# A change to a kernel

A Trainium2 kernel in raw Bass. Each change is traced through the code before it is run; then its result is given, and at the end why.

## The inputs

From the reference program:

~~~python
D_MODEL = 2048
BATCH = 1
SEQ = 256
DEPTH = 1
DEC_BATCH = 8
DEC_SEQ = 16
PAST_LEN = 256
CHUNK = 64
D_POOL = D_MODEL // 4
POOL_WINDOWS = (2, 4, 8, 16)
N_POOL_GROUPS = len(POOL_WINDOWS)
POOL_GROUP = D_POOL // N_POOL_GROUPS
POOL_HIST = max(POOL_WINDOWS) - 1
D_ATTN = D_MODEL - D_POOL
HEAD_DIM = 64
V_DIM = 2 * HEAD_DIM
N_HEADS = D_ATTN // V_DIM
ROT_DIM = HEAD_DIM // 4
ROPE_THETA = 500000.0
Q_BLOCK = 128
D_IN = D_POOL + 3 * D_ATTN
PEER_HEADS = 8
N_KEYS = 128
N_EXPERTS = N_KEYS * N_KEYS
D_KEY = 256
D_HALF = D_KEY // 2
PEER_TOPK = 16
PEER_BLOCK = 128
EPS = 1e-6
kernel_name = "hybrid_pool_diffattn_peer_stream_step"
_drawn_inputs = setup_inputs
def setup_inputs(seed: int = 0) -> dict:
    key = jax.random.key(seed)
    ks = jax.random.split(key, 24)
    f32 = jnp.float32
    nrm = lambda k, shp: jax.random.normal(k, shp, f32)
    return {
        "x_prompt": nrm(ks[0], (BATCH, SEQ, D_MODEL)),
        "x_sample": nrm(ks[1], (DEC_BATCH, DEC_SEQ, D_MODEL)),
        "cache_k": nrm(ks[2], (DEPTH, DEC_BATCH, PAST_LEN, N_HEADS, 2, HEAD_DIM)),
        "cache_v": nrm(ks[3], (DEPTH, DEC_BATCH, PAST_LEN, N_HEADS, V_DIM)),
        "state_pool": nrm(ks[4], (DEPTH, DEC_BATCH, POOL_HIST, D_POOL)),
        "norm1_g": 1.0 + 0.02 * nrm(ks[5], (DEPTH, D_MODEL)),
        "w_in": nrm(ks[6], (DEPTH, D_MODEL, D_IN)) * D_MODEL ** -0.5,
        "w_pool": nrm(ks[7], (DEPTH, N_POOL_GROUPS, POOL_GROUP, POOL_GROUP)) * POOL_GROUP ** -0.5,
        "pool_scale": 1.0 + 0.02 * nrm(ks[8], (DEPTH, D_POOL)),
        "q_norm_g": 1.0 + 0.02 * nrm(ks[9], (DEPTH, HEAD_DIM)),
        "k_norm_g": 1.0 + 0.02 * nrm(ks[10], (DEPTH, HEAD_DIM)),
        "lambda_q1": 0.1 * nrm(ks[11], (DEPTH, HEAD_DIM)),
        "lambda_k1": 0.1 * nrm(ks[12], (DEPTH, HEAD_DIM)),
        "lambda_q2": 0.1 * nrm(ks[13], (DEPTH, HEAD_DIM)),
        "lambda_k2": 0.1 * nrm(ks[14], (DEPTH, HEAD_DIM)),
        "subln_g": 1.0 + 0.02 * nrm(ks[15], (DEPTH, V_DIM)),
        "w_out": nrm(ks[16], (DEPTH, D_MODEL, D_MODEL)) * D_MODEL ** -0.5,
        "norm2_g": 1.0 + 0.02 * nrm(ks[17], (DEPTH, D_MODEL)),
        "w_pq": nrm(ks[18], (DEPTH, D_MODEL, PEER_HEADS * D_KEY)) * D_MODEL ** -0.5,
        "sub_keys": nrm(ks[19], (DEPTH, 2, N_KEYS, D_HALF)) * D_HALF ** -0.5,
        "u_tab": nrm(ks[20], (DEPTH, N_EXPERTS, D_MODEL)) * D_MODEL ** -0.5,
        "v_tab": nrm(ks[21], (DEPTH, N_EXPERTS, D_MODEL)) * PEER_HEADS ** -0.5,
    }
def setup_inputs(seed=0):
    import zlib
    import numpy as np
    out = dict(_drawn_inputs(seed))
    spreads = {}
    factors = {'pool_scale': 50.08, 'q_norm_g': 2.983, 'subln_g': 36.058, 'norm2_g': 19.117}
    for name, (base, spread) in spreads.items():
        noise = np.random.default_rng([zlib.crc32(name.encode()), seed]).standard_normal(out[name].shape)
        drawn = base * np.exp(spread * noise) if base else spread * noise
        out[name] = __import__('jax').numpy.asarray(drawn.astype(out[name].dtype))
    for name, factor in factors.items():
        out[name] = (out[name] * factor).astype(out[name].dtype)
    return out
~~~

## The kernel

This version passes the check below. Parts that the changes do not touch are left out, as marked.

~~~python
import math
from contextlib import ExitStack
import numpy as np
import concourse.bass as bass
from concourse import mybir
P = 128
D = 2048
KC = D // P
SEQ, DEC_B, DEC_S, PAST = 256, 8, 16, 256
NT = (SEQ + DEC_B * DEC_S) // P
T = NT * P
DPOOL, DATT, HEADS, HD, VD = 512, 1536, 12, 64, 128
NG = 3
HG = HEADS // NG
# ... lines 15 to 19 left out
QS = HD ** -0.5
NEG = -3.0e38
W = 512
KQ = 4
TB = 16
NTB = T // TB
N_WIN, N_WOUT, N_WPQ = 40, 16, 16
BASE_POOL = 36
BASE_WOUT = N_WIN
BASE_WPQ = BASE_WOUT + N_WOUT
BASE_U = BASE_WPQ + N_WPQ
BASE_V = BASE_U + P
N_PARTS = 18
U_ROUTE = NT * N_PARTS
# ... lines 34 to 39 stand in the diff
    c = np.zeros((P, C_END), np.float32)
    c[:, C_ID:C_ID + P] = np.eye(P, dtype=np.float32)
    c[:, C_IOTA:C_IOTA + P] = np.arange(P, dtype=np.float32)
    inv = np.float32(500000.0) ** (-np.arange(0, 16, 2, dtype=np.float32) / np.float32(16))
    pos = np.concatenate([np.arange(SEQ), PAST + np.arange(P) % DEC_S]).astype(np.float32)
    ang = (pos[:, None] * inv[None, :].astype(np.float32)).astype(np.float32)
    rope = np.stack([np.cos(ang), np.sin(ang)], 1).astype(np.float32)
    c[:, C_ROPE:C_PM] = rope.reshape(NT, P, 16).transpose(1, 0, 2).reshape(P, 48)
# ... lines 48 to 59 left out
def hybrid_layer(nc, I, O):
    F32, F32R, U32 = mybir.dt.float32, mybir.dt.float32r, mybir.dt.uint32
    ALU, ACT, AX = mybir.AluOpType, mybir.ActivationFunctionType, mybir.AxisListType
    ds = bass.ds
    ctx = ExitStack()
    with ctx:
# ... lines 66 to 69 left out
        def at(name, kb, shape, dt=F32):
            return nc.alloc_sbuf_tensor_at(name, shape, dt, offset=base + int(kb * KB))
        xTh = at("xT_hi", 0, [P, KC, T], F32R)
        xTl = at("xT_lo", 24, [P, KC, T], F32R)
        ringH = at("ring_hi", 48, [P, 2, D], F32R)
        ringL = at("ring_lo", 64, [P, 2, D], F32R)
        raw = at("raw", 80, [P, 2, D])
# ... lines 77 to 79 left out
        MX, WK = 101.5, 149.5
        mixTh = at("mixT_hi", MX, [P, KC, T], F32R)
        mixTl = at("mixT_lo", MX + 24, [P, KC, T], F32R)
        gqk = prm[:, 0:128].rearrange("p (c d) -> p c d", c=2)
        pscale = prm[:, 128:132]
        subg = prm[:, 132:133]
# ... lines 86 to 103 left out
        xin = at("x_tiles", WK, [P, NT, D])
        gbc = at("norm_gain", WK + 24, [P, D])
        junk = at("squares", WK + 32, [P, D])
        xs = at("x_normed", WK + 40, [P, 2, D])
        qk = at("qk", WK, [P, 2, NT, GW])
        vs = at("v_new", WK + 12, [P, NT, GW])
# ... lines 110 to 118 left out
        Ps = at("p_sample", WK + 50, [P, 384])
        Ms = at("combine", WK + 51.5, [P, P])
        wTs = at("wT_sample", WK + 52, [P, 3, P])
        qcur = at("q_blockdiag", WK + 53.5, [P, HG, 32])
# ... lines 123 to 135 stand in the diff
        keyT = at("keysT", MX + 30, [P, 2, P])
        keyr = at("keys_raw", MX + 31, [P, 2, P])
        rT = at("route_T", WK + 48, [P, 3, T])
        onesA = at("onehot_a", WK + 40, [P, 2, 4, P])
# ... lines 140 to 150 left out
        route = at("route", MX + 43, [P, NT, 3, PH * TOPK])
        bst = at("route_stats", WK + 54, [P, 2, PH])
        gsb = at("g_block", WK + 24, [P, 2, P, TB])
        uT = at("u_turned", MX + 24, [P, 2, D])
        aout = at("gelu_out", MX + 40, [P, 2, T])
        zero = at("zeros", WK + 55.5, [P, W])
        gt = at("g_tile", MX, [P, 2, NTB, 8 * TB])
        at_ = at("a_tile", MX + 24, [P, 2, 2, T])
        wt = at("w_tile", MX + 30, [P, 2, 2, T])
        psum = ctx.enter_context(nc.psum_tensor("banks", [P, 8, 512], F32))
        bank = [psum[:, i, :] for i in range(8)]
        pS = [psum[:, 1:3, 0:P], psum[:, 1:3, P:3 * P]]
        Gd = nc.dram_tensor("g_dense", (NTB, P, P * TB), F32, kind="Internal").ap()
        Ad = nc.dram_tensor("a_dense", (P, P, T), F32, kind="Internal").ap()
        names = {}
        def sem(n):
            names[n] = ctx.enter_context(nc.semaphore(n))
            return names[n]
        S_const = sem("s_const")
        x_in = [sem(f"x_in{i}") for i in range(NT)]
        g_in1, g_in2 = sem("gain1_in"), sem("gain2_in")
        raw_ready = [sem("raw_ready0"), sem("raw_ready1")]
        hi_done, lo_done, split_used = sem("hi_done"), sem("lo_done"), sem("split_used")
        n_rt, xs_ready, tr_ready, tr_hi, tr_free = (sem(x) for x in ("n_rt", "xs_ready", "tr_ready", "tr_hi", "tr_free"))
        n_sq = sem("n_sq")
        lam_a, lam_b, lam_c = sem("lam_sums"), sem("lam_exp"), sem("lam_ready")
        proj_ready, proj_free = sem("proj_ready"), sem("proj_free")
        q_sq, q_ss, q_rt, qk_ready = sem("q_sq"), sem("q_ss"), sem("q_rt"), sem("qk_ready")
        kv_stored = sem("kv_stored")
        sT, sTe = sem("s_T"), sem("s_Te")
        p_tr, p_qkT, p_S, p_mx, p_exp, p_W, p_WT, p_WTe, p_o, p_oe = (sem("p_" + x) for x in "tr qkT S mx exp W WT WTe o oe".split())
        kc_in = [sem("k_cache_in0"), sem("k_cache_in1")]
        vc_in = [sem("v_cache_in0"), sem("v_cache_in1")]
        s_q, s_kt, s_kTe, s_S, s_mx, s_exp, s_M, s_w, s_we, s_o, s_oe = (sem("s_" + x) for x in "q kt kTe S mx exp M w we o oe".split())
        o_sq, o_ss, o_rt, o_n, o_t, o_hi, o_lo = (sem("o_" + x) for x in "sq ss rt n t hi lo".split())
        pl_in, pl_zero, pl_tr, pl_up, pl_d, pl_mm, pl_hi, pl_lo = (sem("pl_" + x) for x in "in zero tr up d mm hi lo".split())
        pool_out = sem("pool_out")
        h_in, h_done = sem("h_in"), sem("h_done")
        key_in, key_tr, key_ev, qT_rdy, qT_ev, sc_rdy, sc_ev = (sem(x) for x in "key_in key_tr key_ev qT_rdy qT_ev sc_rdy sc_ev".split())
        cur_ready, cur_free, best_rdy, best_exp, rt_ready, rt_tr, rt_ev = (sem(x) for x in "cur_ready cur_free best_rdy best_exp rt_ready rt_tr rt_ev".split())
        ab_ready, g_mm, g_ev = sem("ab_ready"), sem("g_mm"), sem("g_ev")
        g_store = [sem("g_store0"), sem("g_store1")]
        u_turn, gelu_done = sem("u_turn"), sem("gelu_done")
        a_store = [sem("a_store0"), sem("a_store1")]
        a_in = [sem("a_in0"), sem("a_in1")]
        gg_in = [sem("gt_in0"), sem("gt_in1")]
        w_mult, wh_done, wl_done, z_done, acc_done, y_done = (sem(x) for x in "w_mult wh_done wl_done z_done acc_done y_done".split())
        y_out = sem("y_out")
        g_free, a_free = sem("g_free"), sem("a_free")
        pool_passed, dve_passed = sem("pool_passed"), sem("dve_passed")
        ident = cst[:, C_ID:C_ID + P]
        iota = cst[:, C_IOTA:C_IOTA + P]
        u_v = I["u_tab"][0].rearrange("(r i q) (a d) -> a i q r d", r=4, i=32, q=P, a=4)
        v_v = I["v_tab"][0].rearrange("(p q) d -> p q d", q=P)
        def wait_block(eng, t, blk, n_last):
            if t < NT - 1:
                eng.wait_ge(proj_ready, blk * 2 + (t + 1))
            else:
                eng.wait_ge(split_used, n_last + 3)
        block = ctx.enter_context(nc.Block())
        @block.sync
        def _(sp):
            def load(n, slot, parts, free):
                sp.wait_ge(free[0], free[1])
                for dst, src in parts:
                    sp.dma_start(dst, src).then_inc(raw_ready[slot], 16)
            def weight_step(n, slot, w, kq, cols):
                load(n, slot, [(raw[:, slot, k * W:(k + 1) * W], w[(kq * KQ + k) * P:(kq * KQ + k + 1) * P, cols])
                               for k in range(KQ)], (lo_done, n + 1))
            with sp.Fori(0, NG) as g:
                for s in range(12):
                    blk, kq = divmod(s, 4)
                    weight_step(g * 12 + s, s % 2, I["w_in"][0], kq, ds(g * GW + DPOOL + blk * DATT, W))
# ... lines 224 to 231 stand in the diff
                    n = nb * 4 + (BASE_WPQ + kq)
                    load(n, kq % 2, [(raw[32 * a:32 * a + 32, kq % 2, :].rearrange("p (b n) -> p b n", b=KQ),
                                      pq[a, :, kq * KQ:(kq + 1) * KQ, ds(nb * W, W)]) for a in range(4)], (lo_done, n + 1))
            with sp.Fori(0, P // 2) as mp:
                for k in range(2):
                    m = mp * 2 + k
                    load(m, k, [(raw[32 * a:32 * a + 32, k, :].rearrange("p (q r d) -> p q r d", r=4, q=1),
                                 u_v[a, :, ds(m, 1), :, :]) for a in range(4)], (u_turn, m + 1))
# ... lines 240 to 243 left out
            for dh in range(2):
                with sp.Fori(0, 8) as it:
                    for s in range(8):
                        v = it * 8 + (dh * 64 + s)
                        n = it * 8 + (dh * 64 + s + BASE_V)
                        slot = s % 2
                        if s % 4 == 0:
                            sp.wait_ge(w_mult, it * 8 + (dh * 64 + s + 4))
                            q16 = it * 2 + s // 4
                            sp.dma_start(gt[:, s // 4, :, :],
                                         Gd.rearrange("b p x -> p b x")[:, :, ds(q16 * P, P)]).then_inc(gg_in[s // 4], 16)
                        sp.wait_ge(w_mult, it * 8 + (dh * 64 + s + 7))
                        i2 = it * 16 + 2 * s
                        sp.dma_start(at_[:, slot, :, :], Ad[ds(i2, 2), :, :].rearrange("q p t -> p q t")).then_inc(a_in[slot], 16)
                        load(n, slot, [(raw[32 * a:32 * a + 32, slot, :].rearrange("p (q d) -> p q d", q=2),
                                        v_v[32 * a:32 * a + 32, ds(i2, 2), dh * 1024:(dh + 1) * 1024]) for a in range(4)],
                             (lo_done, n + 1))
            sp.wait_ge(y_done, 12)
            for t in range(2):
                sp.dma_start(O["y_prompt"][0, t * P:(t + 1) * P, :], hh[:, t, :]).then_inc(y_out, 16)
            sp.dma_start(O["y_sample"].rearrange("b s d -> (b s) d"), hh[:, 2, :]).then_inc(y_out, 16)
            sp.wait_ge(y_out, 48)
            sp.wait_ge(kv_stored, NG * 96)
            sp.wait_ge(pool_out, 16 * 9)
        @block.gpsimd
        def _(pool):
            pool.sem_inc(g_free, 2)
            pool.sem_inc(a_free, 2)
            def loop_wait(sem, value, signal=pool_passed):
                pool.wait_ge(sem, value)
                pool.sem_inc(signal, 1)
            pool.wait_ge(tr_free, 12)
            with pool.Fori(0, NG) as g:
                for b in range(DEC_B):
                    j = b % 2
                    loop_wait(s_kt, g * 8 + (b + 1))
                    kv = I["cache_k"][0, b].rearrange("(c p) h m e -> p c (h m e)", p=P)
                    pool.dma_start(kc[:, j, :, :], kv[:, :, ds(g * GW, GW)]).then_inc(kc_in[j], 16)
                    loop_wait(s_o, g * 8 + (b + 1))
                    vv = I["cache_v"][0, b].rearrange("(c p) h e -> p c (h e)", p=P)
                    pool.dma_start(vc[:, j, :, :], vv[:, :, ds(g * GW, GW)]).then_inc(vc_in[j], 16)
                    if b == 1:
                        loop_wait(qk_ready, g * 2 + 2)
                        loop_wait(proj_free, g * 9 + (3 + 9))
# ... lines 288 to 291 left out
                        for t in range(2):
                            pool.dma_start(kp[t * P:(t + 1) * P, ds(g * GW, GW)], qk[:, 1, t, :]).then_inc(kv_stored, 16)
                            pool.dma_start(vp[t * P:(t + 1) * P, ds(g * GW, GW)], vs[:, t, :]).then_inc(kv_stored, 16)
                        pool.dma_start(ks[:, ds(g * GW, GW)], qk[:, 1, 2, :]).then_inc(kv_stored, 16)
                        pool.dma_start(vv[:, ds(g * GW, GW)], vs[:, 2, :]).then_inc(kv_stored, 16)
            pool.wait_ge(proj_free, 3 + 30)
            pool.dma_start(O["pool_prompt"][0, 0], ptok[P - HIST:P, 1, :]).then_inc(pool_out, 16)
            for b in range(DEC_B):
                pool.dma_start(O["pool_sample"][0, b], ptok[16 * b + 1:16 * b + 16, 2, :]).then_inc(pool_out, 16)
            def store_gelu(m, k):
                loop_wait(gelu_done, m + 3)
                pool.dma_start(Ad[ds(m, 1), :, :].rearrange("o p x -> (o p) x"), aout[:, k, :]).then_inc(a_store[k], 16)
# ... lines 304 to 310 left out
            with pool.Fori(0, NTB // 2) as it:
                for sl in range(2):
# ... lines 313 to 316 left out
                    pool.dma_start(Gd[ds(it * 2 + sl, 1), :, :].rearrange("o p x -> (o p) x"),
# ... lines 318 to 323 left out
        @block.scalar
        def _(act):
            A = nc.scalar.activation
            for one in (p_oe, s_kTe, s_exp, s_we, s_oe, rt_ev):
                act.sem_inc(one, 1)
            act.sem_inc(gelu_done, 2)
            act.sem_inc(g_ev, 2)
            act.dma_start(cst[:, :], I["cst"]).then_inc(S_const, 16)
            for m, nme in enumerate(("q_norm_g", "k_norm_g")):
                act.dma_start(gqk[:, m, :], I[nme].broadcast_to([P, HD])).then_inc(S_const, 16)
            act.dma_start(pscale, I["pool_scale"][0].rearrange("(g c) -> c g", c=P)).then_inc(S_const, 16)
            act.dma_start(subg, I["subln_g"].rearrange("o c -> c o")).then_inc(S_const, 16)
            for m, nme in enumerate(("lambda_q1", "lambda_k1", "lambda_q2", "lambda_k2")):
                act.dma_start(xs[:, 1, m * HD:(m + 1) * HD], I[nme].broadcast_to([P, HD])).then_inc(S_const, 16)
            xp = [I["x_prompt"][0, 0:P, :], I["x_prompt"][0, P:2 * P, :], I["x_sample"].rearrange("b s d -> (b s) d")]
            for t in range(NT):
                act.dma_start(xin[:, t, :], xp[t]).then_inc(x_in[t], 16)
            act.dma_start(gbc[:, :], I["norm1_g"].broadcast_to([P, D])).then_inc(g_in1, 16)
            def split_hi(n, slot, src=None):
                if src is None:
                    act.wait_ge(raw_ready[slot], n * 32 + (64 - 32 * (slot % 2)))
                act.wait_ge(split_used, n + 1)
                A(ringH[:, slot, :], raw[:, slot, :], ACT.Copy).then_inc(hi_done, 1)
            def norm_part(p, src, ready):
                for t in range(NT):
# ... lines 349 to 351 left out
                A(rtx, ssx, ACT.Sqrt, scale=1.0 / D, bias=epsv).then_inc(n_rt, 1)
                for t in range(NT):
                    for q in range(4):
                        n = p * 12 + t * 4 + q
                        act.wait_ge(tr_ready, n + 1)
                        A(xTh[:, 4 * q:4 * q + 4, t * P:(t + 1) * P],
                          bank[3 + q][:, :].rearrange("p (k t) -> p k t", k=4), ACT.Copy).then_inc(tr_hi, 1)
            act.wait_ge(S_const, 16 * 9)
            act.wait_ge(z_done, 1)
            act.wait_ge(lam_a, 1)
            A(lame, lamin[:, 0:2], ACT.Exp).then_inc(lam_b, 1)
            norm_part(0, xin, lambda t: (x_in[t], 16))
            for s in range(AHEAD):
                split_hi(s, s % 2)
            with act.Fori(0, NG) as g:
                def evac_block(blk, tiles=range(NT)):
                    dst = qk[:, blk, :, :] if blk < 2 else vs[:, :, :]
                    for t in tiles:
                        wait_block(act, t, g * 3 + blk, g * 12 + (4 * blk + 3))
                        A(dst[:, t, :], bank[t][:, :], ACT.Copy).then_inc(proj_free, 1)
                for s in range(AHEAD, 12):
                    split_hi(g * 12 + s, s % 2)
                    m = s // 4 - 1
                    if s in (4, 8):
                        evac_block(m)
                        act.wait_ge(proj_free, g * 9 + (3 + 3 * m + 3))
                        A(sq[:, m * 3 * GW:(m + 1) * 3 * GW], qk[:, m, :, :].rearrange("p b c -> p (b c)"), ACT.Square).then_inc(q_sq, 1)
                    if s in (5, 9):
                        act.wait_ge(q_ss, g * 2 + (m + 1))
                        A(rt48[:, 24 * m:24 * m + 24], ss48[:, 24 * m:24 * m + 24], ACT.Sqrt, scale=1.0 / HD, bias=epsv).then_inc(q_rt, 1)
# ... lines 382 to 414 left out
                for b in range(DEC_B):
# ... lines 416 to 430 left out
                    if b in (0, 2):
                        split_hi(g * 12 + (12 + b // 2), b // 2)
                    if b == 7:
                        split_hi(g * 12 + 14, 0)
# ... lines 435 to 438 left out
                A(sq[:, 0:D], oall[:, :, :].rearrange("p a b -> p (a b)"), ACT.Square).then_inc(o_sq, 1)
                act.wait_ge(o_ss, g + 1)
                A(ro16, so16, ACT.Sqrt, scale=1.0 / VD, bias=epsv).then_inc(o_rt, 1)
                for i in range(4):
                    act.wait_ge(o_t, g * 4 + (i + 1))
                    if i < 2:
                        A(mixTh[:, ds(g * 4 + (4 + 2 * i), 2), 0:SEQ], bank[3 + i][:, :].rearrange("p (h t) -> p h t", h=2),
                          ACT.Copy, scale=subg).then_inc(o_hi, 1)
                    else:
                        for b in range(4):
                            c0 = SEQ + 16 * (4 * (i - 2) + b)
                            last = A(mixTh[:, ds(g * 4 + 4, 4), c0:c0 + 16],
                                     bank[3 + i][:, b * P:(b + 1) * P].rearrange("p (h t) -> p h t", h=4)[:, :, 0:16],
                                     ACT.Copy, scale=subg)
                        last.then_inc(o_hi, 1)
                act.wait_ge(kv_stored, g * 96 + 96)
            for kq in range(AHEAD, 4):
                split_hi(BASE_POOL + kq, kq % 2)
            act.wait_ge(o_lo, 13)
            act.wait_ge(kv_stored, NG * 96)
            act.dma_start(hist[0:DEC_B * HIST, :], I["state_pool"][0].rearrange("b j c -> (b j) c")).then_inc(pl_in, 16)
            act.dma_start(wpl[:, :, :], I["w_pool"][0].rearrange("g c d -> c g d")).then_inc(pl_in, 16)
# ... lines 461 to 466 stand in the diff
            for gg in range(4):
                act.wait_ge(pl_tr, gg + 1)
                A(ub[:, gg, 16:272], bank[3 + gg][:, 0:256], ACT.Copy)
                A(ub[:, gg, 272:528].rearrange("p (b s) -> p b s", b=8)[:, :, 16:32],
                  bank[3 + gg][:, 256:384].rearrange("p (b s) -> p b s", b=8), ACT.Copy).then_inc(pl_up, 1)
            act.wait_ge(pl_tr, 5)
            for gg in range(4):
# ... lines 474 to 488 stand in the diff
            act.wait_ge(key_tr, 1)
            A(keyT[:, :, :].rearrange("p c k -> p (c k)"), bank[7][:, 0:256], ACT.Copy).then_inc(key_ev, 1)
            def score_evac(nb):
                for t in range(NT):
                    act.wait_ge(sc_rdy, nb * 3 + t + 1)
                    A(scores[:, t, nb * W:(nb + 1) * W], bank[4 + t][:, :], ACT.Copy).then_inc(sc_ev, 1)
            for nb in range(4):
                for kq in range(4):
                    split_hi(BASE_WPQ + nb * 4 + kq, kq % 2)
                    if kq == 1 and nb > 0:
                        score_evac(nb - 1)
                for sub in range(4):
                    if sub < 3:
                        act.wait_ge(qT_rdy, nb * 3 + sub + 1)
                    else:
                        act.wait_ge(split_used, BASE_WPQ + nb * 4 + 3 + 3)
                    A(qTk[:, sub, :], bank[sub][:, 0:T], ACT.Copy).then_inc(qT_ev, 1)
            score_evac(3)
            act.wait_ge(sc_ev, 12)
            def u_hi(m, k):
                act.wait_ge(u_turn, m + 3)
                act.wait_ge(split_used, m + (BASE_U + 1))
                A(ringH[:, k, :].rearrange("p (b r i) -> p r b i", b=KC, r=4),
                  uT[:, k, :].rearrange("p (r b i) -> p r b i", r=4, b=KC), ACT.Copy).then_inc(hi_done, 1)
            def gelu(m, k):
                act.wait_ge(split_used, m + (BASE_U + 3))
                act.wait_ge(a_free, m + 1)
                A(aout[:, k, :], bank[k][:, 0:T], ACT.Gelu_apprx_tanh).then_inc(gelu_done, 1)
            u_hi(0, 0)
            with act.Fori(0, NT) as t:
                act.wait_ge(cur_free, t + 1)
                A(sc[:, :, :].rearrange("p a b -> p (a b)"), scores[:, ds(t, 1), :].rearrange("p o x -> p (o x)"), ACT.Copy).then_inc(cur_ready, 1)
# ... lines 521 to 528 left out
            A(rT[:, :, :].rearrange("p a t -> p (a t)")[:, 0:2 * T].rearrange("p (c t) -> p c t", c=2),
              psum[:, 4:6, 0:T], ACT.Copy)
            A(rT[:, 2, :], bank[6][:, 0:T], ACT.Copy).then_inc(rt_ev, 1)
# ... lines 532 to 552 left out
            for dh in range(2):
                with act.Fori(0, 8) as it:
                    for s in range(8):
                        split_hi_v = it * 8 + (BASE_V + dh * 64 + s)
                        split_hi(split_hi_v, s % 2)
# ... lines 558 to 560 left out
        def _(dve):
# ... lines 562 to 572 left out
                V.tensor_scalar(tmp, tmp, -0.5, 1.5, ALU.mult, ALU.add)
                drain()
                V.tensor_tensor(r, r, tmp, ALU.mult)
                drain()
            for one in (o_lo, cur_free):
                dve.sem_inc(one, 1)
            dve.sem_inc(lo_done, 2)
            V.memset(epsv, EPS).then_inc(z_done, 1)
            dve.wait_ge(S_const, 16 * 9)
            lv = xs[:, 1, 0:4 * HD].rearrange("p (m c e) -> p m c e", m=2, c=2)
            V.tensor_tensor(xs[:, 1, 512:640].rearrange("p (m e) -> p m e", m=2), lv[:, :, 0, :], lv[:, :, 1, :], ALU.mult)
            drain()
            V.tensor_reduce(lamin[:, 0:2], xs[:, 1, 512:640].rearrange("p (m e) -> p m e", m=2), AX.X, ALU.add).then_inc(lam_a, 1)
            dve.wait_ge(lam_b, 1)
            V.tensor_tensor(lamv, lame[:, 0:1], lame[:, 1:2], ALU.subtract)
            drain()
# ... lines 589 to 594 left out
            def split_lo(n, slot):
                dve.wait_ge(hi_done, n + 1)
                V.tensor_tensor(ringL[:, slot, :], raw[:, slot, :], ringH[:, slot, :].bitcast(F32), ALU.subtract).then_inc(lo_done, 1)
            def norm_part(p, src, gain):
                dve.wait_ge(n_rt, p + 1)
                refined_rsqrt(rrx, rtx, ssx, nwt[:, 0:3], D)
                dve.wait_ge(*gain)
                def scaled(t):
                    if t == 2:
                        dve.wait_ge(tr_ready, p * 12 + 4)
                    if p == 0:
                        V.scalar_tensor_tensor(out=xs[:, t % 2, :], in0=src[:, t, :], scalar=rrx[:, t:t + 1], in1=gbc[:, :],
                                               op0=ALU.mult, op1=ALU.mult).then_inc(xs_ready, 1)
                    else:
                        for a in range(4):
                            last = V.scalar_tensor_tensor(
                                out=xs[:, t % 2, :].rearrange("p (b a j) -> p a b j", b=KC, a=4)[:, a, :, :],
                                in0=src[:, t, a * 512:(a + 1) * 512].rearrange("p (b j) -> p b j", b=KC), scalar=rrx[:, t:t + 1],
                                in1=gbc[:, a * 512:(a + 1) * 512].rearrange("p (b j) -> p b j", b=KC),
# ... lines 614 to 628 left out
            norm_part(0, xin, (g_in1, 16))
            dve.wait_ge(tr_free, 12)
            for s in range(AHEAD):
                split_lo(s, s % 2)
            with dve.Fori(0, NG) as g:
                rope = cst[:, C_ROPE:C_PM].rearrange("p (t c e) -> p t c e", t=NT, c=2)
# ... lines 635 to 702 left out
                for b in range(DEC_B):
# ... lines 704 to 714 left out
                    if b in (2, 4):
                        split_lo(g * 12 + (12 + b // 2 - 1), b // 2 - 1)
                    if b == 7:
                        split_lo(g * 12 + 14, 0)
                dve.wait_ge(o_sq, g + 1)
                V.tensor_reduce(so16, sq[:, 0:D].rearrange("p (a e) -> p a e", e=VD), AX.X, ALU.add).then_inc(o_ss, 1)
# ... lines 721 to 724 left out
                V.tensor_tensor(oall[:, :, :], oall[:, :, :], rn16.unsqueeze(2).broadcast_to([P, 16, VD]), ALU.mult).then_inc(o_n, 1)
                for i in range(4):
                    dve.wait_ge(o_hi, g * 4 + (i + 1))
                    if i < 2:
                        mh = mixTh[:, ds(g * 4 + (4 + 2 * i), 2), 0:SEQ]
                        ml = mixTl[:, ds(g * 4 + (4 + 2 * i), 2), 0:SEQ]
                        V.scalar_tensor_tensor(out=ml, in0=bank[3 + i][:, :].rearrange("p (h t) -> p h t", h=2), scalar=subg,
                                               in1=mh.bitcast(F32), op0=ALU.mult, op1=ALU.subtract).then_inc(o_lo, 1)
                    else:
                        for b in range(4):
                            c0 = SEQ + 16 * (4 * (i - 2) + b)
                            last = V.scalar_tensor_tensor(
                                out=mixTl[:, ds(g * 4 + 4, 4), c0:c0 + 16],
                                in0=bank[3 + i][:, b * P:(b + 1) * P].rearrange("p (h t) -> p h t", h=4)[:, :, 0:16], scalar=subg,
                                in1=mixTh[:, ds(g * 4 + 4, 4), c0:c0 + 16].bitcast(F32), op0=ALU.mult, op1=ALU.subtract)
# ... lines 740 to 750 stand in the diff
            for g in range(4):
                lo_c = 2 * w - 1
# ... lines 753 to 758 stand in the diff
                V.scalar_tensor_tensor(out=dT[:, g, 16:SEQ], in0=dsts[g][:, g, 32:272], scalar=wn, in1=ub[:, g, 32:272],
                                       op0=ALU.mult, op1=ALU.subtract)
                V.scalar_tensor_tensor(out=dT[:, g, SEQ:T].rearrange("p (b s) -> p b s", b=8),
                                       in0=dsts[g][:, g, 272:528].rearrange("p (b s) -> p b s", b=8)[:, :, 16:32], scalar=wn,
                                       in1=ub[:, g, 272:528].rearrange("p (b s) -> p b s", b=8)[:, :, 16:32],
                                       op0=ALU.mult, op1=ALU.subtract)
# ... lines 765 to 770 stand in the diff
                                       in1=mixTh[:, gg, :].bitcast(F32), op0=ALU.mult, op1=ALU.subtract).then_inc(pl_lo, 1)
            def add_residual(nb):
                for t in range(NT):
# ... lines 774 to 783 stand in the diff
            for s in range(16):
                split_lo(BASE_WPQ + s, s % 2)
            dve.drain().then_inc(u_turn, 2)
            def turn(m, k):
# ... lines 788 to 790 left out
            def u_lo(m, k):
                dve.wait_ge(hi_done, m + (BASE_U + 1))
                V.tensor_tensor(ringL[:, k, :].rearrange("p (b r i) -> p r b i", b=KC, r=4),
                                uT[:, k, :].rearrange("p (r b i) -> p r b i", r=4, b=KC),
                                ringH[:, k, :].bitcast(F32).rearrange("p (b r i) -> p r b i", b=KC, r=4), ALU.subtract).then_inc(lo_done, 1)
# ... lines 796 to 798 left out
            def route_index(t, c, part):
                if part == 0:
                    V.tensor_tensor(eqb[:, :, :, :], bhf[:, c].unsqueeze(3).broadcast_to(full),
                                    cst[:, C_IOTA:C_IOTA + 16].unsqueeze(1).unsqueeze(1).broadcast_to(full), ALU.is_equal)
                elif part == 1:
                    V.tensor_tensor(eqb[:, :, :, :], eqb[:, :, :, :], tfh[:, :, c:c + 1, :].broadcast_to(full), ALU.mult)
                else:
                    V.tensor_reduce(route[:, ds(t, 1), 1 + c, :].rearrange("p o (h k) -> p (o h) k", h=PH), eqb[:, :, :, :], AX.X, ALU.add)
            def routing_part(t, j):
# ... lines 808 to 814 left out
                elif j in (1, 4):
# ... lines 816 to 818 left out
                elif j == 2:
                    for i in range(16):
                        V.match_replace(sc[:, i, :], tv[:, i, 0:8], sc[:, i, :], NEG)
                elif j == 5:
                    V.tensor_copy(tf[:, :, :], ti[:, :, :]).then_inc(cur_free, 1)
                    V.tensor_tensor(cand[:, :, :].rearrange("p h (a b) -> p h a b", a=TOPK), tvh[:, :, 0, :].unsqueeze(3).broadcast_to(full),
                                    tvh[:, :, 1:2, :].broadcast_to(full), ALU.add)
                elif j in (6, 9):
# ... lines 827 to 829 left out
                elif j in (7, 10):
# ... lines 831 to 836 left out
                elif j == 11:
# ... lines 838 to 841 left out
                    V.tensor_tensor(bv[:, :, :], bv[:, :, :], bst[:, 0, :].unsqueeze(2).broadcast_to([P, PH, TOPK]), ALU.subtract).then_inc(best_rdy, 1)
# ... lines 843 to 845 left out
                else:
# ... lines 847 to 852 left out
                    V.tensor_tensor(route[:, ds(t, 1), 0, :].rearrange("p o (h k) -> p (o h) k", h=PH), bv[:, :, :],
                                    bst[:, 1, :].unsqueeze(2).broadcast_to([P, PH, TOPK]), ALU.mult).then_inc(rt_ready, 1)
# ... lines 855 to 891 left out
            for dh in range(2):
                with dve.Fori(0, 8) as it:
                    for s in range(8):
                        slot = s % 2
                        dve.wait_ge(a_in[slot], it * 64 + 16 * (dh * 32 + s // 2 + 1))
                        dve.wait_ge(gg_in[s // 4], it * 16 + 16 * (dh * 8 + 1))
                        V.tensor_tensor(wt[:, slot, :, :].rearrange("p q (b t) -> p q b t", t=TB),
                                        at_[:, slot, :, :].rearrange("p q (b t) -> p q b t", t=TB),
                                        gt[:, s // 4, :, :].rearrange("p b (q t) -> p q b t", q=8)[:, 2 * (s % 4):2 * (s % 4) + 2, :, :],
                                        ALU.mult).then_inc(w_mult, 1)
                        split_lo(it * 8 + (BASE_V + dh * 64 + s), slot)
                        dve.wait_ge(wh_done, it * 8 + (dh * 64 + s + 1))
                        V.tensor_tensor(xTl[:, 2 * slot:2 * slot + 2, :], wt[:, slot, :, :],
                                        xTh[:, 2 * slot:2 * slot + 2, :].bitcast(F32), ALU.subtract).then_inc(wl_done, 1)
                dve.wait_ge(acc_done, dh + 1)
                for t in range(NT):
                    for c in range(2):
                        ysl = hh[:, t, dh * 1024 + c * W:dh * 1024 + (c + 1) * W]
                        V.tensor_tensor(ysl, bank[2 * t + c][:, :], ysl, ALU.add).then_inc(y_done, 1)
        @block.tensor
        def _(pe):
            MM, TR = nc.tensor.matmul, nc.tensor.transpose
            for one in (p_WT, s_S, s_w):
                pe.sem_inc(one, 1)
            pe.sem_inc(split_used, 2)
            pe.sem_inc(s_o, 2)
            pe.sem_inc(s_kt, 2)
            pe.sem_inc(g_mm, 2)
            pe.wait_ge(S_const, 16 * 9)
            def norm_part(p):
                for t in range(NT):
                    pe.wait_ge(xs_ready, p * 3 + t + 1)
                    for q in range(4):
                        n = p * 12 + t * 4 + q
                        if n >= 4:
                            pe.wait_ge(tr_free, n - 3)
                        for i in range(4):
                            k = 4 * q + i
                            last = TR(bank[3 + q][:, i * P:(i + 1) * P], xs[:, t % 2, k * P:(k + 1) * P], ident)
                        last.then_inc(tr_ready, 1)
                pe.wait_ge(tr_free, p * 12 + 12)
            def three(out, h1, l1, h2, l2, first, last):
# ... lines 934 to 952 stand in the diff
                    weight_tile(n, slot, kq, t, xh, xl, free)
            norm_part(0)
            pe.sem_inc(proj_free, 3)
            for s in range(AHEAD):
                weight_step(s, s % 2, s, xTh, xTl, lambda t: (proj_free, t + 1))
            with pe.Fori(0, NG) as g:
                def w_in_tile(s, t):
                    weight_tile(g * 12 + s, s % 2, s % 4, t, xTh, xTl, lambda t: (proj_free, g * 9 + (s // 4 * 3 + t + 1)))
                for s in range(AHEAD, 12):
                    for t in range(NT - 1 if s == 11 else NT):
# ... lines 963 to 985 left out
                def p_values(m):
                    h, qt = divmod(m, 2)
# ... lines 988 to 1008 left out
                pe.wait_ge(o_lo, g * 4 + 1)
# ... lines 1010 to 1016 left out
                pe.wait_ge(proj_free, g * 9 + (3 + 7))
# ... lines 1018 to 1020 left out
                pe.wait_ge(proj_free, g * 9 + (3 + 9))
# ... lines 1022 to 1056 left out
                for t in range(NT):
                    w_in_tile(14, t)
                pe.wait_ge(o_n, g + 1)
                for i in range(4):
                    for j in range(4):
                        last = TR(bank[3 + i][:, j * P:(j + 1) * P], oall[:, 4 * i + j, :], ident)
# ... lines 1063 to 1070 stand in the diff
                last.then_inc(pl_tr, 1)
            pe.wait_ge(pl_in, 32)
            nh = DEC_B * HIST
# ... lines 1074 to 1087 stand in the diff
                last = TR(bank[7][:, c * P:(c + 1) * P], keyr[:, c, :], ident)
            last.then_inc(key_tr, 1)
            pe.wait_ge(key_ev, 1)
            def key_scores(nb):
                pe.wait_ge(qT_ev, nb * 4 + 4)
                if nb:
                    pe.wait_ge(sc_ev, nb * 3)
                for t in range(NT):
# ... lines 1096 to 1099 left out
            pe.wait_ge(h_done, 12)
            for nb in range(4):
                for kq in range(4):
                    n = BASE_WPQ + nb * 4 + kq
                    pe.wait_ge(lo_done, n + 3)
                    for sub in range(4):
                        if kq == 0 and nb:
                            pe.wait_ge(qT_ev, (nb - 1) * 4 + sub + 1)
                        for k in range(KQ):
                            c = slice(k * W + sub * P, k * W + (sub + 1) * P)
                            last = three(bank[sub][:, 0:T], ringH[:, kq % 2, c], ringL[:, kq % 2, c],
                                         xTh[:, kq * KQ + k, :], xTl[:, kq * KQ + k, :], kq == 0 and k == 0, kq == 3 and k == KQ - 1)
                        if sub == 3:
                            last.then_inc(split_used, 1)
                        elif kq == 3:
                            last.then_inc(qT_rdy, 1)
                    if kq == 0 and nb:
                        key_scores(nb - 1)
            key_scores(3)
            def u_step(m, k):
                pe.wait_ge(lo_done, m + (BASE_U + 3))
                pe.wait_ge(gelu_done, m + 1)
                for b in range(KC):
                    c = slice(b * P, (b + 1) * P)
                    last = three(bank[k][:, 0:T], ringH[:, k, c], ringL[:, k, c], xTh[:, b, :], xTl[:, b, :], b == 0, b == KC - 1)
                last.then_inc(split_used, 1)
# ... lines 1126 to 1152 left out
            for dh in range(2):
# ... lines 1154 to 1157 left out
                with pe.Fori(0, 8) as it:
                    for s in range(8):
                        slot = s % 2
# ... lines 1161 to 1169 left out
                        last.then_inc(split_used, 1)
# ... lines 1171 to 1196 left out
~~~

## The check

Each version is built for the chip and then run in the instruction-level simulator with its race detector on. The run must end, and the outputs must be finite and agree with the reference within bounds. A version can fail by a data race, a semaphore race, a deadlock, NaN or inf, wrong values, a read of memory that it has not written, or a refusal by the build. The simulator fills memory that was never written with NaN and refuses most reads of bytes that still belong to an earlier tile.

## Change 1, to the kernel above

~~~diff
--- before.py
+++ after.py
@@ -34,6 +34,7 @@
 U_DENSE = 4 * (NTB // 2)
 U_REST = P - U_ROUTE - U_DENSE
 AHEAD = 3
+W_OUT_ORDER = (1, 2, 3, 0)
 C_ID, C_IOTA, C_ROPE, C_PM, C_SM, C_SEL, C_CV, C_INV = 0, 128, 256, 304, 368, 608, 736, 738
 C_END = C_INV + 64 + 6
 def constants():
@@ -123,13 +124,13 @@
         qTs = at("qT_sample", WK + 54, [P, HG, P])
         kTn = at("kT_new", WK + 56, [P, HG, P])
         UP = 528
-        ub = at("pool_in", WK, [P, 4, UP])
-        sA = at("pool_a", WK + 8.25, [P, 4, UP])
-        sB = at("pool_b", WK + 16.5, [P, 4, UP])
-        dT = at("pool_d", WK + 24.75, [P, 4, T])
-        ptok = at("pool_tok", WK + 30.75, [P, NT, W])
-        hist = at("pool_hist", WK + 36.75, [P, W])
-        wpl = at("w_pool", WK + 38.75, [P, 4, P])
+        ub = at("pool_in", 6, [P, 4, UP])
+        sA = at("pool_a", 24, [P, 4, UP])
+        sB = at("pool_b", 32.25, [P, 4, UP])
+        dT = at("pool_d", 14.25, [P, 4, T])
+        ptok = at("pool_tok", 0, [P, NT, W])
+        hist = at("pool_hist", WK + 42, [P, W])
+        wpl = at("w_pool", WK + 44, [P, 4, P])
         hh = at("h", WK, [P, NT, D])
         scores = at("scores", MX, [P, NT, D])
         qTk = at("qT_keys", MX + 24, [P, 4, T])
@@ -224,8 +225,8 @@
             for kq in range(4):
                 weight_step(BASE_POOL + kq, kq % 2, I["w_in"][0], kq, ds(0, W))
             with sp.Fori(0, 4) as nb:
-                for kq in range(4):
-                    weight_step(nb * 4 + (BASE_WOUT + kq), kq % 2, I["w_out"][0], kq, ds(nb * W, W))
+                for i, kq in enumerate(W_OUT_ORDER):
+                    weight_step(nb * 4 + (BASE_WOUT + i), i % 2, I["w_out"][0], kq, ds(nb * W, W))
             pq = I["w_pq"][0].rearrange("(a b j) n -> a j b n", a=4, b=KC)
             with sp.Fori(0, 4) as nb:
                 for kq in range(4):
@@ -461,6 +462,9 @@
             for t in range(NT):
                 wait_block(act, t, 9, BASE_POOL + 3)
                 A(ptok[:, t, :], bank[t][:, :], ACT.Copy).then_inc(proj_free, 1)
+            for t in range(NT):
+                act.dma_start(hh[:, t, :], xp[t]).then_inc(h_in, 16)
+            act.dma_start(gbc[:, :], I["norm2_g"].broadcast_to([P, D])).then_inc(g_in2, 16)
             split_hi(BASE_WOUT, 0)
             split_hi(BASE_WOUT + 1, 1)
             act.wait_ge(pl_zero, 1)
@@ -474,15 +478,12 @@
                 last = A(ub[:, gg, 272:528].rearrange("p (b s) -> p b s", b=8)[:, :, 1:16],
                          bank[7][:, gg * 120:(gg + 1) * 120].rearrange("p (b s) -> p b s", b=8), ACT.Copy)
             last.then_inc(pl_up, 1)
+            split_hi(BASE_WOUT + 2, 0)
+            split_hi(BASE_WOUT + 3, 1)
             for gg in range(4):
                 act.wait_ge(pl_mm, gg + 1)
                 A(mixTh[:, gg, :], bank[3 + gg][:, 0:T], ACT.Copy, scale=pscale[:, gg:gg + 1]).then_inc(pl_hi, 1)
-            act.wait_ge(pl_lo, 4)
-            act.wait_ge(pool_out, 16 * 9)
-            for t in range(NT):
-                act.dma_start(hh[:, t, :], xp[t]).then_inc(h_in, 16)
-            act.dma_start(gbc[:, :], I["norm2_g"].broadcast_to([P, D])).then_inc(g_in2, 16)
-            for s in range(2, 16):
+            for s in range(4, 16):
                 split_hi(BASE_WOUT + s, s % 2)
             norm_part(1, hh, lambda t: (h_done, 10 + t))
             act.dma_start(keyr[:, :, :], I["sub_keys"][0].rearrange("c k d -> k c d")).then_inc(key_in, 16)
@@ -740,11 +741,10 @@
                         last.then_inc(o_lo, 1)
             for kq in range(AHEAD, 4):
                 split_lo(BASE_POOL + kq, kq % 2)
-            dve.wait_ge(kv_stored, NG * 96)
-            dve.wait_ge(o_lo, 13)
-            V.memset(ub[:, :, :], 0.0).then_inc(pl_zero, 1)
             split_lo(BASE_WOUT, 0)
             split_lo(BASE_WOUT + 1, 1)
+            dve.wait_ge(split_used, BASE_POOL + 3 + 3)
+            V.memset(ub[:, :, :], 0.0).then_inc(pl_zero, 1)
             dve.wait_ge(pl_up, 5)
             src, w = ub, 1
             dsts = [sA, sB, sA, sB]
@@ -753,6 +753,8 @@
                 V.tensor_tensor(dsts[g][:, g:4, lo_c:UP], src[:, g:4, lo_c:UP], src[:, g:4, lo_c - w:UP - w], ALU.add)
                 drain()
                 src, w = dsts[g], 2 * w
+                if g == 1:
+                    split_lo(BASE_WOUT + 2, 0)
             inv = cst[:, C_INV:C_INV + 64].rearrange("p (g t) -> p g t", g=4)
             for g in range(4):
                 wn = 1.0 / 2 ** (g + 1)
@@ -765,6 +767,7 @@
                 V.tensor_tensor(dT[:, g, 0:16], dsts[g][:, g, 16:32], inv[:, g, :], ALU.mult)
                 drain()
                 V.tensor_tensor(dT[:, g, 0:16], dT[:, g, 0:16], ub[:, g, 16:32], ALU.subtract).then_inc(pl_d, 1)
+            split_lo(BASE_WOUT + 3, 1)
             for gg in range(4):
                 dve.wait_ge(pl_hi, gg + 1)
                 V.scalar_tensor_tensor(out=mixTl[:, gg, :], in0=bank[3 + gg][:, 0:T], scalar=pscale[:, gg:gg + 1],
@@ -774,10 +777,10 @@
                     wait_block(dve, t, 10 + nb, BASE_WOUT + 4 * nb + 3)
                     hs = hh[:, t, nb * W:(nb + 1) * W]
                     V.tensor_tensor(hs, bank[t][:, :], hs, ALU.add).then_inc(h_done, 1)
-            for s in range(2, 16):
+            dve.wait_ge(h_in, 48)
+            for s in range(4, 16):
                 split_lo(BASE_WOUT + s, s % 2)
                 if s % 4 == 0:
-                    dve.wait_ge(h_in, 48)
                     add_residual(s // 4 - 1)
             add_residual(3)
             norm_part(1, hh, (g_in2, 16))
@@ -934,19 +937,20 @@
                 MM(out, h1, h2, start=first, stop=False)
                 MM(out, h1, l2, start=False, stop=False)
                 return MM(out, l1, h2, start=False, stop=last)
-            def weight_tile(n, slot, kq, t, xh, xl, free):
+            def weight_tile(n, slot, kq, t, xh, xl, free, order=(0, 1, 2, 3)):
                 if t == 0:
                     pe.wait_ge(lo_done, n + 3)
-                if kq == 0:
+                begin, end = kq == order[0], kq == order[3]
+                if begin:
                     pe.wait_ge(*free(t))
                 for k in range(KQ):
                     c = slice(k * W, (k + 1) * W)
                     ts = slice(t * P, (t + 1) * P)
                     last = three(bank[t][:, :], xh[:, kq * KQ + k, ts], xl[:, kq * KQ + k, ts],
-                                 ringH[:, slot, c], ringL[:, slot, c], kq == 0 and k == 0, kq == 3 and k == KQ - 1)
+                                 ringH[:, slot, c], ringL[:, slot, c], begin and k == 0, end and k == KQ - 1)
                 if t == NT - 1:
                     last.then_inc(split_used, 1)
-                elif kq == 3:
+                elif end:
                     last.then_inc(proj_ready, 1)
             def weight_step(n, slot, kq, xh, xl, free):
                 for t in range(NT):
@@ -1063,8 +1067,13 @@
                     last.then_inc(o_t, 1)
             for kq in range(AHEAD, 4):
                 weight_step(BASE_POOL + kq, kq % 2, kq, xTh, xTl, lambda t: (proj_free, 27 + t + 1))
+            def w_out_tile(i, t):
+                nb, pos = divmod(i, 4)
+                weight_tile(BASE_WOUT + i, i % 2, W_OUT_ORDER[pos], t, mixTh, mixTl,
+                            lambda t: (h_done, (nb - 1) * 3 + t + 1) if nb else (proj_free, 30 + t + 1), W_OUT_ORDER)
             pe.wait_ge(o_lo, 13)
-            pe.wait_ge(proj_free, 3 + 30)
+            for t in range(NT):
+                w_out_tile(0, t)
             for gg in range(4):
                 for t in range(NT):
                     last = TR(bank[3 + gg][:, t * P:(t + 1) * P], ptok[:, t, gg * P:(gg + 1) * P], ident)
@@ -1074,14 +1083,18 @@
             for gg in range(4):
                 last = TR(bank[7][:, gg * nh:(gg + 1) * nh], hist[0:nh, gg * P:(gg + 1) * P], cst[0:nh, C_ID:C_ID + nh])
             last.then_inc(pl_tr, 1)
+            for t in range(NT):
+                w_out_tile(1, t)
+            w_out_tile(2, 0)
+            w_out_tile(2, 1)
             for gg in range(4):
                 pe.wait_ge(pl_d, gg + 1)
                 MM(bank[3 + gg][:, 0:T], wpl[:, gg, :], dT[:, gg, :], start=True, stop=True).then_inc(pl_mm, 1)
+            w_out_tile(2, 2)
             pe.wait_ge(pl_lo, 4)
-            for s in range(16):
-                nb, kq = divmod(s, 4)
-                weight_step(BASE_WOUT + s, s % 2, kq, mixTh, mixTl,
-                            lambda t, nb=nb: (h_done, (nb - 1) * 3 + t + 1) if nb else (proj_free, 30 + t + 1))
+            for i in range(3, 16):
+                for t in range(NT):
+                    w_out_tile(i, t)
             norm_part(1)
             pe.wait_ge(key_in, 16)
             for c in range(2):
~~~

### Trace

1. The diff, hunk by hunk.
 - Constants: `W_OUT_ORDER = (1, 2, 3, 0)` is new.
 - Buffers: `ptok` moves to KB 0–6, `ub` to 6–14.25, `dT` to 14.25–20.25, `sA` to 24–32.25, `sB` to 32.25–40.5. `hist` goes to WK+42 and `wpl` to WK+44.
 - Sync queue: w_out row blocks load in the new order.
 - Scalar: the `hh` and `gbc` loads come earlier; the waits `pl_lo` 4 and `pool_out` 144 go; w_out splits 2 and 3 come earlier.
 - Vector: the `ub` memset waits on `split_used`; splits 2 and 3 move into the pooling code; the `h_in` wait moves.
 - Tensor: `weight_tile` gets `order`; w_out steps 0–2 are interleaved with pool work, in banks 0–2 beside banks 3–7.

2. Sizes of the moved buffers. `ub` is 4×528×4 = 8448 B, which is 8.25 KB, so it ends at 14.25. `dT` is 4×384×4 = 6144 B, ending at 20.25. `ptok` is 3×512×4 = 6144 B, ending at 6. `sA` and `sB` end at 32.25 and 40.5. They do not overlap each other, but they lie over `xTh` (0–24) and `xTl` (24–48). The addresses are already allocated, so space does not grow.

3. Does the `ptok` write hit `xTh` while the tensor engine still reads it? `ptok[:, 0, :]` waits for `proj_ready` ≥ 9·2+1 = 19, signalled by the last matmul of tile 0 in the kq=3 step. Tiles 1 and 2 of that step are still to come, and they read `xTh` chunks 12–15. One chunk is 384×4 = 1536 B, so those lie at KB 18–24. `ptok` covers chunks 0–3, read only in kq=0. The Trainium skill's TensorE page says matmuls start and complete in program order, so the kq=0 reads are finished. This closes.

4. The `ub` memset covers chunks 4 to about 9. It waits for `split_used` ≥ 36+3+3 = 42. The count starts at 2 and step 39 raises it to 42, so every read of `xT` is done. `sA`, `sB` and `dT` are written later on the same engine. The scalar engine writes `ub` after `pl_zero`. This closes.

5. Can the interleaved order deadlock?
 - Step 40 needs `lo_done` 43, which is 2 plus 41 splits. `split_lo(40)` needs `hi_done` 41; `split_hi(40)` needs `split_used` 41, given by step 38. The raw wait is 40·32+64 = 1344 = 21 loads×64. Good.
 - `w_out_tile(0, t)` waits for `proj_free` 31, 32, 33, all reached by the three `ptok` copies. The transposes then follow with `ptok` complete.
 - `split_hi(42)` needs `split_used` 43, given by step 40, already issued ahead of the pool transposes. `split_lo(42)` at `g == 1` needs `hi_done` 43; the scalar engine reaches it after `pl_tr` 5, which the tensor engine gives before w_out step 1.
 - Step 41 needs `lo_done` 44, from `split_lo(41)` before the memset. `split_hi(43)` needs `split_used` 44, from step 41.
 - Tiles 0 and 1 of step 42 need `lo_done` 45, from `split_lo(42)`. Then `pl_d` arrives from the vector loop without further tensor work.
 - `split_lo(43)` needs `hi_done` 44, issued by the scalar engine before it waits on `pl_mm`. Step 43 needs `lo_done` 46 and `pl_lo` 4, both reachable. No cycle appears.

6. Is the accumulation still right? With order (1, 2, 3, 0), `begin` is kq=1 and `end` is kq=0. Row block kq of w_out is loaded at position i, and the stationary chunks use the same kq. Step 40 reads `mixTh` chunks 4–7 after `o_lo` 13, so attention output is ready. Steps 41 and 42 read 8–15. Step 43 reads chunks 0–3 after `pl_lo` 4. Groups in banks 0–2 stay open while pool matmuls with `start=True` use banks 3–6 and the transposes banks 3–7. The PSUM page limits a clear to its own bank, so the partial sums survive. Step 44 starts again at kq=1 after `h_done`. The old call with the default order is unchanged in effect. `proj_ready` now rises at kq=0, position 3, so `10+nb` in `add_residual` still counts correctly.

7. The earlier `hh` load writes WK to WK+24, and `gbc` WK+24 to +32. The scalar queue has already waited for `o_lo` 13 and `kv_stored` 288, so `qk` and `vs` stores have landed and the printed attention output chain is finished. The pool buffers no longer lie there; `hist` and `wpl` are above. `add_residual` comes after `h_in` 48. The later `xs` at WK+40 covers `hist` and `wpl`, both consumed before `pl_hi`, which the vector engine waits for. Some attention buffers have left-out addresses; the printed lines give no conflict.

8. Now the deleted wait, `act.wait_ge(pool_out, 16 * 9)`. The gpsimd queue waits for `proj_free` 33 and issues nine DMAs that read `ptok`, each `.then_inc(pool_out, 16)`. Formerly that wait stood before the `gbc` load, whose bytes WK+24–32 overlapped the old `ptok` at WK+30.75. The load no longer overlaps it. Who now overwrites `ptok`? `norm_part(1)` on the scalar engine does: `A(xTh[:, 4 * q:4 * q + 4, t * P:(t + 1) * P], ...)` with q = 0 writes chunks 0–3, KB 0–6, exactly the bytes of `ptok`.

9. What orders those DMA reads before that write? The write waits for `tr_ready` 13, whose producer follows `xs_ready`, `n_rt` and `h_done`. These come from the w_out chain, which depends on the pool transposes of `ptok` but not on the output DMAs. `proj_free` 33 is a common ancestor: it lets the DMAs start and says nothing of their end. The only printed wait left on `pool_out` is `sp.wait_ge(pool_out, 16 * 9)` at the very end of the sync queue, after `y_out`.

10. Could another signal stand in? The gpsimd queue's next signals come from loop waits and stores after the DMA issue, and the DMA page says only the full completion count shows that the transfer has landed; issue is not completion. `h_in` and `g_in2` belong to other DMAs, and the same page says DMAs through one engine are not ordered by that. Three lines in the scalar `norm_part` and some of the vector one are left out. The diff adds no `pool_out` wait. The printed lines therefore leave a DMA read and a scalar write of the same SBUF bytes unordered.

11. Weighing. The counts, banks and row order hold. The long w_out phase would normally let the nine small DMAs finish in time, so values might come out right, but elapsed time is no ordering and a race detector is on. The forecast is a data race on `ptok` against the second write of `xTh`, left by removing the `pool_out` wait. The remaining doubt is the left-out `norm_part` lines and a detector that sees only overlap in time.

Verdict before the run: it fails with a data race (chance of passing: 14 in 100).

### Result

The version failed with a data race.

~~~text
RaceCondition: Single-core race (core 0)
WRITE(xT_hi_49) without proper synchronization with prior op READ(pool_tok_83) that updates pool_out to 16, but this WRITE only waited on pool_out >= 0. The prior op is SDMA packets on SWDGE queue 0 (qPoolDynamic) engines 0,1,2,3,4,5,6,7,8,9,10,11,12,13,14 (#66 on engine 0).
Prior Instruction I-1422 :  PL DMACopy wait:S[proj_free]>=33 out=[dt.float32@out_pool_prompt_set:[[512, 15], [1, 512]]] in=[dt.float32@pool_tok_83_set+174080:[[1536, 15], [1, 512]]] queue=qPoolDynamic mode=Copy oob_is_err=True cce_op=AluOpType.bypass single_packet=False ant_dge_precooked=False  update:S[pool_out]+=16
Current Instruction I-2233 : ACT Activation wait:S[tr_ready]>=13 out=[dt.float32r@xT_hi_49_set:[[6144, 128], [384, 4], [1, 128]]] in=[dt.float32@banks_set+1536:[[4096, 128], [1, 512]], 0, 1, 0] func=ActivationFunctionType.Copy  update:S[tr_hi]++1
~~~

## Trying a fix

Steps 8 and 9 found this: I-1422 reads `pool_tok_83` and updates `pool_out`; I-2233 writes `xT_hi_49`, has waited only on `pool_out >= 0`. This repair supplies all 144 counts before that write, just ahead of scalar `norm_part(1)`, leaving the early `hh` and `gbc` loads alone.

~~~diff
--- before.py
+++ after.py
@@ -486,4 +486,5 @@
             for s in range(4, 16):
                 split_hi(BASE_WOUT + s, s % 2)
+            act.wait_ge(pool_out, 16 * 9)
             norm_part(1, hh, lambda t: (h_done, 10 + t))
             act.dma_start(keyr[:, :, :], I["sub_keys"][0].rearrange("c k d -> k c d")).then_inc(key_in, 16)
~~~

The nine DMAs each add 16, so 144 means every read of `ptok` has ended before the scalar engine writes `xTh`. They need only `proj_free` 33, which the scalar engine signals much earlier, so no cycle arises. No buffer moves. `dT` and `ub` under `xTh` are covered through `pl_mm` and `pl_d`. What remains is a second fault behind the first, perhaps in a later phase whose lines are left out. Chance of passing: 88 in 100.

The patched version passed the check.

The run confirms the cure in the simulator; the patched version was not run on a chip. The early `hh` and `gbc` loads stay. Whatever `norm_part(1)` does before its first `xTh` write, likely the squares, now waits too. "every read of `ptok`" is too wide: 144 counts the nine DMAs; `pl_tr` covers the transposes. "They need only `proj_free` 33" leaves out the gpsimd queue's earlier waits, such as `s_o`.

## Why change 1 failed

The deciding rule comes from the DMA page of the Trainium skill: only the full completion count shows that a DMA's transfer has ended, so where nothing else orders the two, an engine's write over bytes that the DMA reads must come after that count. Before the change, the deleted wait guarded the `gbc` load over the old `ptok`, which did not touch `xTh`. A chip has the same hole: a late DMA would store normalised values in the pool outputs (not run).

The trace in hindsight. The forecast of a data race was right. Steps 8 and 9 decided it, and step 10 rightly ruled out a stand-in for the completion count. Its remark that DMAs through one engine are not ordered is too wide: within one ring, a later packet's write comes after an earlier packet's read. The `h_in` and `g_in2` loads are issued from the scalar engine and the output DMAs from gpsimd, which use different queues, so its conclusion holds. The recounts hold: 2+40 = 42 for the memset, 1344 = 21·64 for the raw wait, 43 to 46 for `lo_done`. Step 11 left open the unprinted `norm_part` lines and a detector that sees only overlap in time; neither hid the race. Step 7 rested partly on left-out attention addresses. No second fault was named, and the patched version, which adds one wait and keeps the rest of the change, passed the check; that supports steps 3 to 7.

To carry over. When a buffer that a DMA still reads is moved onto other bytes and its completion wait is deleted, find the next writer of the new bytes and check that the DMA's full semaphore count is waited on before that write, directly or through a chain of waits. One exception is a write by a later packet in the same ring, which already comes after the earlier packet's read.
